# A change to a kernel

A Trainium2 kernel in raw Bass. Each change is traced through the code before it is run; then its result is given, and at the end why.

## The inputs

From the reference program:

~~~python
D_MODEL = 1024
BATCH = 1
SEQ = 512
DEPTH = 1
DEC_BATCH = 8
DEC_SEQ = 16
PAST_LEN = 256
CHUNK = 64
WINDOW = 128
N_BACK = WINDOW // CHUNK
ATTN_WIDTH = D_MODEL // 2
HEAD_DIM = 64
N_HEADS = ATTN_WIDTH // HEAD_DIM
N_KV_HEADS = 2
Q_PER_KV = N_HEADS // N_KV_HEADS
KV_WIDTH = N_KV_HEADS * HEAD_DIM
SSM_WIDTH = D_MODEL - ATTN_WIDTH
SSM_GROUP = 16
SSM_GROUPS = SSM_WIDTH // SSM_GROUP
SSM_STATE = 64
PROJ_WIDTH = ATTN_WIDTH + 2 * KV_WIDTH + SSM_WIDTH
N_EXPERT_GROUPS = 4
EXPERTS_PER_GROUP = 8
N_EXPERTS = N_EXPERT_GROUPS * EXPERTS_PER_GROUP
TOP_K = 2
D_EXPERT = D_MODEL // 2
EPS = 1e-6
NEG = -1e30
kernel_name = 'hymba_swa_sink_s5_hmoe_stream_step'
~~~

The reference program's inputs, by name, type and shape:

~~~text
x_prompt: float32 [1, 512, 1024]
x_sample: float32 [8, 16, 1024]
cache_k: float32 [1, 8, 128, 2, 64]
cache_v: float32 [1, 8, 128, 2, 64]
state_ssm_re: float32 [1, 8, 32, 64]
state_ssm_im: float32 [1, 8, 32, 64]
g_norm_mix: float32 [1, 1024]
w_in: float32 [1, 1024, 1280]
attn_sinks: float32 [1, 8]
ssm_a_re: float32 [1, 32, 64]
ssm_a_im: float32 [1, 32, 64]
ssm_log_dt: float32 [1, 32]
ssm_b_re: float32 [1, 32, 64, 16]
ssm_b_im: float32 [1, 32, 64, 16]
ssm_c_re: float32 [1, 32, 16, 64]
ssm_c_im: float32 [1, 32, 16, 64]
ssm_d: float32 [1, 512]
w_glu: float32 [1, 512, 512]
b_glu: float32 [1, 512]
g_attn_out: float32 [1, 512]
g_ssm_out: float32 [1, 512]
w_out: float32 [1, 1024, 1024]
g_norm_ffn: float32 [1, 1024]
w_router_group: float32 [1, 1024, 4]
b_router_group: float32 [1, 4]
w_router_expert: float32 [1, 1024, 32]
b_router_expert: float32 [1, 32]
w_exp_gate: float32 [1, 32, 1024, 512]
w_exp_up: float32 [1, 32, 1024, 512]
w_exp_down: float32 [1, 32, 512, 1024]
g_final: float32 [1024]
~~~

## The kernel

This version passes the check below. Parts that the changes do not touch are left out, as marked.

~~~python
from contextlib import ExitStack
import numpy as np
import concourse.bass as bass
from concourse import mybir
F32 = mybir.dt.float32
BF16 = mybir.dt.bfloat16
I32 = mybir.dt.int32
U32 = mybir.dt.uint32
ALU = mybir.AluOpType
ACT = mybir.ActivationFunctionType
AX = mybir.AxisListType
P = 128
D = 1024
SEQ = 512
NB, LS = 8, 16
TOK = SEQ + NB * LS
NT = TOK // P
KD = D // P
HD = 64
NKV, QPK = 2, 4
WIN = 128
NK = WIN + LS
G, GC, NS = 32, 16, 64
R = G // 2
T = 8
NC = TOK // T
NCP = SEQ // T
W = 512
GB = W // P
PROJ = 1280
NE, NEG_G, EPG, DE = 32, 4, 8, 512
NR = NEG_G + NE
TT = 64
KH = DE // P
TILES_MAX = 2 * TOK // TT + NE
EPS = 1e-6
SCALE = HD ** -0.5
OP_PAIR = (0, 1, 2, 0, 2, 1, 2, 1, 2, 1)
TABLES = 2 * R + 4 * R * GC + 2 * R * NB
MASKED = -1e30
NO_ROW = 4096.0
MAGIC = 1.5 * 2.0 ** 23
TWO_PI = (6.28125, 0.0019350051879882812, 3.019916050561733e-07)
def build(nc, a, o):
    with ExitStack() as ctx:
        def sb(name, shape, dt=F32):
            return ctx.enter_context(nc.sbuf_tensor(name, shape, dt))
        def sem(name):
            return ctx.enter_context(nc.semaphore(name))
        slot = [sb(f"slot{i}", [P, 12288]) for i in range(2)]
# ... lines 51 to 61 left out
                   for i in range(3)]
        w_u = slot[1][:, 0:4096].rearrange("p (k n) -> p k n", k=KD)
        w_qkv = slot[1][:, 4096:10240].rearrange("p (k n) -> p k n", k=KD)
        w_att = slot[1][:, 4096:8192].rearrange("p (k n) -> p k n", k=GB)
        w_ssm = slot[1][:, 0:4096].rearrange("p (k n) -> p k n", k=GB)
        w_glu = slot[1][:, 8192:10240].rearrange("p (k n) -> p k n", k=GB)
        rot = [slot[1][:, 8192 + 1024 * i:9216 + 1024 * i].rearrange("p (r n) -> p r n", r=R)
               for i in range(2)]
        kern = slot[1][:, 0:4096].rearrange("p (g m) -> p g m", g=G)
        decay = slot[0][:, 3072:4096].rearrange("p (r n) -> p r n", r=R)
        x_t = reg_h.rearrange("p (k t) -> p k t", k=KD)
        spare = slot[0][:, 2560:3584]
        states = reg_h[:, 0:2560].rearrange("p (r i n) -> p r i n", r=R, i=2)
# ... lines 75 to 87 left out
        resid = reg_f.rearrange("p (i n) -> p i n", i=NT)
# ... lines 89 to 117 left out
        before = sb("before", [P, P])
# ... lines 119 to 130 left out
        stat = sb("stat", [P, 8, NT])
# ... lines 132 to 134 left out
        both, place, le_m = [kv_f[:, 640 + 160 * n:800 + 160 * n].rearrange("p (i e) -> p i e", i=NT)
                             for n in range(3)]
# ... lines 137 to 170 left out
        pp = [ctx.enter_context(nc.psum_tensor(f"pair{i}", [P, 2, 512], F32)) for i in range(4)]
# ... lines 172 to 184 left out
        u_scr = nc.dram_tensor("u_scr", [W, T, NC], F32).ap()
        y_scr = nc.dram_tensor("y_scr", [W, T, NC], F32).ap()
        resid_scr = nc.dram_tensor("resid_scr", [TOK, D], F32).ap()
        hf_scr = nc.dram_tensor("hf_scr", [2 * TOK, DE], F32).ap()
        y_scr2 = nc.dram_tensor("y_scr2", [4 * TOK + P, DE], F32).ap()
        names = """
# ... lines 191 to 196 left out
            y_out_done y_stored y_in gelu_done glu_ps sig_done mix_done mixsq_done sc_ps neg_done
            exp_done norm_done pt_ps pt_out av_ps av_sq attn_done attn_z vnew_in states_out cache_out
            ssq_ps rs_act rs_done op_ps op_out ffn_sq ffn_done xf_tr xf_out lg_ps lg_out route_act
            pair_done place_ps pos_done mixsum_done weighed resid_kept resid_back down_part sel_ready
            xt_ready xt_copied gu_ready sg_ready h_ready ht_ready ht_copied y_ready
            y_copied fin_out fin_sq fin_ms fin_sqrt fin_done sc_read base_step place_ready rows_done
            pow_ready ffn_ms ffn_sqrt fin_ss diag_done summed sq_sum rot_done w_r_done lg_read""".split()
        names += [f"{n}_in{q}" for n, held in (("gate", 4), ("up", 3), ("down", 3)) for q in range(held)]
        names += [f"got{i}" for i in range(NT)]
        s = {n: sem(n) for n in names}
        gate_in, up_in, down_in = [[s[f"{n}_in{q}"] for q in range(held)]
                                   for n, held in (("gate", 4), ("up", 3), ("down", 3))]
        got_in = [s[f"got{i}"] for i in range(NT)]
        def logits(i):
            return pp[3][:, 1, 256:256 + NR] if i == 2 else pp[3][:, 0, NR * i:NR * i + NR]
        block = ctx.enter_context(nc.Block())
        def tiles_of(eng, e):
            first = eng.value_load(first_i[0:1, bass.ds(e, 1)], min_val=0, max_val=TILES_MAX - 1)
            end = eng.value_load(first_i[0:1, bass.ds(e + 1, 1)], min_val=1, max_val=TILES_MAX)
            return first, end
        gate_v, up_v, down_v = a["w_exp_gate"], a["w_exp_up"], a["w_exp_down"]
        @block.sync
        def _(sp):
# ... lines 220 to 230 left out
            sp.wait_ge(s["proj_ps"], 6)
            sp.dma_start(w_att, a["w_out"][:, 0:GB]).then_inc(s["in_w_att"], 16)
            for b in range(GB):
                sp.wait_ge(s["u_out"], b + 1)
# ... lines 235 to 256 left out
            sp.wait_ge(s["streams_ready"], 1)
            sp.dma_start(resid[:, 0:2], rows_of(a["x_rows"])[:, 0:2]).then_inc(s["in_resid"], 16)
            sp.wait_ge(s["conv_in"], 16 * T)
            sp.dma_start(w_ssm, a["w_out"][:, GB:KD]).then_inc(s["out_w"], 16)
            sp.wait_ge(s["states_done"], 3)
            sp.dma_start(w_glu, a["w_glu"].rearrange("(k p) n -> p k n", p=P)).then_inc(s["out_w"], 16)
            for b in range(NB):
                sp.dma_start(v_new[:, b, :], kv_row[LS * b:LS * b + LS, NT - 1, P:256]).then_inc(s["vnew_in"], 16)
            sp.wait_ge(s["y_out_done"], 8)
            ys = y_scr.rearrange("(g c) t n -> t c g n", c=GC)
            for t in range(T):
# ... lines 268 to 271 left out
            sp.dma_start(o["state_sample"], h_dec[:]).then_inc(s["states_out"], 16)
            def load_gate(g, e):
                sp.dma_start(gate_m[g], gate_v[e]).then_inc(gate_in[g], 16)
            def load_up(q, e):
                sp.dma_start(up_m[q], up_v[e]).then_inc(up_in[q], 16)
            def load_down(q, e):
                sp.dma_start(down_m[q], down_v[e]).then_inc(down_in[q], 16)
            sp.wait_ge(s["y_ps"], 8)
            load_gate(0, 0)
            load_up(0, 0)
            load_down(0, 0)
            hf_rows = hf_scr.rearrange("(i p h) n -> i p (h n)", p=P, h=2)
            sp.wait_ge(s["av_ps"], NT)
            sp.dma_start(resid[:, 2:NT], rows_of(a["x_rows"])[:, 2:NT]).then_inc(s["in_resid"], 16)
            sp.dma_start(w_r, a["w_router"].rearrange("(p k) n -> p k n", k=KD)).then_inc(s["in_rows"], 16)
            sp.dma_start(gf[:], a["g_norm_ffn"].rearrange("o (p k) -> (o p) k", k=KD)).then_inc(s["in_rows"], 16)
            sp.dma_start(g_ffn[:], a["g_norm_ffn"].to_broadcast((P, D))).then_inc(s["in_rows"], 16)
            sp.dma_start(g_fin[:], a["g_final"].to_broadcast((P, D))).then_inc(s["in_rows"], 16)
            sp.wait_ge(s["glu_ps"], GB)
            sp.dma_start(down_m[1][:, 0:2048], down_v[1][:, 0:2048]).then_inc(s["down_part"], 16)
            sp.wait_ge(s["op_ps"], NT)
            load_up(1, 1)
            for i in range(NT - 1):
                sp.wait_ge(s["op_out"], NT + i + 1)
                sp.dma_start(rows_of(resid_scr)[:, i], resid[:, i, :]).then_inc(s["resid_kept"], 16)
                sp.wait_ge(s["ffn_done"], i + 1)
                sp.dma_start(hf_rows[i], hf[i]).then_inc(s["hf_kept"], 16)
            sp.wait_ge(s["op_ps"], 2 * NT)
            load_gate(1, 1)
            load_gate(2, 2)
            sp.wait_ge(s["op_out"], 2 * NT)
            sp.dma_start(rows_of(resid_scr)[:, NT - 1], resid[:, NT - 1, :]).then_inc(s["resid_kept"], 16)
            sp.wait_ge(s["ffn_done"], NT)
            sp.dma_start(hf_rows[NT - 1], hf[NT - 1]).then_inc(s["hf_kept"], 16)
# ... lines 306 to 314 left out
            def load_expert(n, e, more):
                done = sp.value_load(first_i[0:1, bass.ds(e - 2, 1)], min_val=1, max_val=TILES_MAX)
                sp.wait_ge(s["gu_ready"], done)
                load_up(n % 3, e)
                if more:
                    load_gate((n + 1) % 4, e + 1)
                sp.wait_ge(s["y_ready"], done)
                load_down(n % 3, e)
# ... lines 323 to 329 left out
            sp.wait_ge(s["y_ready"], done)
            sp.dma_start(resid, rows_of(resid_scr)).then_inc(s["resid_back"], 16)
            y_rows = y_scr2[0:4 * TOK].rearrange("(i p k h) n -> i p k (h n)", p=P, k=2, h=2)
            sp.wait_ge(s["rows_done"], 1)
# ... lines 334 to 344 left out
            def step(ins):
                steps[0] += 1
                ins.then_inc(s["pool_step"], 1)
                pool.wait_ge(s["pool_step"], steps[0])
# ... lines 349 to 386 left out
            pool.sem_inc(s["pow_ready"], 1)
# ... lines 388 to 421 left out
            def gather():
                pool.sem_inc(s["row_asked"], 1)
                pool.indirect_dma_start(xrow, None, hf_scr, bass.IndirectOffsetOnAxis(row_u[:], 0),
                                        bounds_check=2 * TOK - 1, oob_is_err=False).then_inc(s["row_in"], 16)
            pool.sem_inc(s["sel_ready"], 1)
            pool.sem_inc(s["xt_ready"], 1)
            def put_rows():
                pool.sem_inc(s["row_asked"], 1)
                pool.indirect_dma_start(y_scr2, bass.IndirectOffsetOnAxis(y_now[:], 0), y_out, None,
                                        bounds_check=4 * TOK + P - 1, oob_is_err=False).then_inc(s["y_kept"], 16)
# ... lines 432 to 487 left out
        def _(pe):
# ... lines 489 to 491 left out
            def project(n):
                t = pp[n % 2] if n < 6 else pp[2]
                if n == 6:
                    pe.wait_ge(s["in_w_u"], 16)
                elif n >= 2:
                    pe.wait_ge(s["proj_out"], n - 1 if n < 6 else n)
                for k in range(KD):
                    if n == 0 and k % 2 == 0:
                        pe.wait_ge(s["xg_done"], k // 2 + 1)
                    pe.matmul(t[:, 0, :], columns[n][:, k, :], x_t[:, k, 0:SEQ], start=k == 0, stop=k == KD - 1)
                    ins = pe.matmul(t[:, 1, 0:P], columns[n][:, k, :], x_t[:, k, SEQ:TOK],
                                    start=k == 0, stop=k == KD - 1)
                ins.then_inc(s["proj_ps"], 1)
# ... lines 505 to 518 left out
            def chunk_sums(h):
                q, i = h // 2, h % 2
                if h >= 2:
                    pe.wait_ge(s["sum_out"], h - 1)
                for j in range(4):
                    r = 4 * q + j
                    for m in range(2):
                        ins = pe.matmul(pp[2][HD * m:HD * m + HD, i, NC * j:NC * j + NC],
                                        sum_w[:, r, i, HD * m:HD * m + HD], u_c[:, 2 * r + m, :],
                                        start=True, stop=True)
                ins.then_inc(s["sum_ps"], 1)
# ... lines 530 to 543 left out
            def ssm_out(q):
                if q >= 1:
                    pe.wait_ge(s["y_out_done"], 2 * q)
                for j in range(4):
                    r = 4 * q + j
                    out = [pp[2][:, m, NC * j:NC * j + NC] for m in range(2)]
                    for m in range(2):
                        pe.matmul(out[m], conv_w[:, 2 * r + m, :], u_c[:, 2 * r + m, :], start=True, stop=False)
                    for i in range(2):
                        for m in range(2):
                            rows = slice(HD * m, HD * m + HD)
                            ins = pe.matmul(out[m], out_tab[rows, r, i].rearrange("p t c -> p (t c)"),
                                            states[rows, r, i, :], start=False, stop=i == 1)
                            if j == 3 and i == 1:
                                ins.then_inc(s["y_ps"], 1)
            def turn_kv():
                pe.wait_ge(s["proj_out"], 6)
                for n, (x, i) in enumerate([(v_t, i) for i in range(NT)] + [(k_t, NT - 2), (k_t, NT - 1)]):
                    ins = pe.transpose(pp[3][:, n // 4, P * (n % 4):P * (n % 4) + P], x[:, P * i:P * i + P], ident[:])
                ins.then_inc(s["kv_ps"], 1)
            def scores(n):
                m, hp = n // 2, n % 2
# ... lines 566 to 578 left out
            def turn_probs(n):
                m = n // 2
                pe.wait_ge(s["norm_done"], n + 1)
                pe.wait_ge(s["proj_out"], 6)
                if n >= 1:
                    pe.wait_ge(s["pt_out"], n)
                pr = soft[n % 3].rearrange("p (h n) -> p h n", h=QPK)
                for kt in range(0 if m else 1, 2):
                    for h in range(QPK):
                        ins = pe.transpose(pp[1][:, kt, P * h:P * h + P], pr[:, h, P * kt:P * kt + P], ident[:])
                ins.then_inc(s["pt_ps"], 1)
            def weighted(m):
                pe.wait_ge(s["pt_out"], 2 * m + 2)
                if m >= 1:
                    pe.wait_ge(s["attn_done"], m)
                first = 0 if m else 1
                for kt in range(first, 2):
                    for v in range(NKV):
                        ins = pe.matmul(pp[3][HD * v:HD * v + HD, 0, :],
                                        kv_row[:, m - 1 + kt, P + HD * v:P + HD * v + HD],
                                        turned[kt][:, 512 * v:512 * v + 512], start=kt == first, stop=kt == 1)
                ins.then_inc(s["av_ps"], 1)
            def squares(m):
                pe.wait_ge(s["av_sq"], m + 1)
                if m == NT - 1:
                    pe.wait_ge(s["rs_done"], 1)
                sq = rstd_row if m == NT - 1 else av_sqr
                for h in range(QPK):
                    ins = pe.matmul(pp[3][:, 1, m:m + 1], sq[:, P * h:P * h + P], ones[:, 0:1],
                                    start=h == 0, stop=h == QPK - 1)
                ins.then_inc(s["ssq_ps"], 1)
            def out_project(t, n):
                i, m = t % NT, t // NT
                left = (attn_t, mix_t)[m]
                if n == 0 and t >= 2:
                    earlier = [u + 1 for u in range(t) if OP_PAIR[u] == OP_PAIR[t]]
                    if earlier:
                        pe.wait_ge(s["op_out"], earlier[-1])
                for k in range(GB):
                    ins = pe.matmul(pp[OP_PAIR[t]][:, n, :], left[:, k, P * i:P * i + P],
                                    (w_att, w_ssm)[m][:, k, 512 * n:512 * n + 512], start=k == 0, stop=k == GB - 1)
                if n == 1:
                    ins.then_inc(s["op_ps"], 1)
            pe.wait_ge(s["in_w_k"], 16)
            project(0)
            pe.wait_ge(s["sq_sum"], 1)
            pe.matmul(pp[2][:, 0, :], ones[:], x_sq[:, 0, 0:SEQ], start=True, stop=True)
            pe.matmul(pp[2][:, 1, 0:P], ones[:], x_sq[:, 0, SEQ:TOK], start=True, stop=True).then_inc(s["rstd_ps"], 1)
            pe.wait_ge(s["in_w_qkv"], 32)
# ... lines 628 to 660 left out
            pe.wait_ge(s["in_w_att"], 16)
            pe.wait_ge(s["attn_done"], 2)
            pe.wait_ge(s["sc_read"], 8)
            pe.wait_ge(s["pt_out"], 8)
# ... lines 665 to 668 left out
            pe.wait_ge(s["kern_out"], 8)
            pe.wait_ge(s["states_done"], 3)
            for q in range(4):
                ssm_out(q)
            pe.wait_ge(s["streams_ready"], 1)
            pe.wait_ge(s["in_attn"], 32)
            pe.wait_ge(s["op_out"], 2)
            for j in range(3):
                bs = range(3 * j, min(3 * j + 3, NB))
                if j == 2:
                    pe.wait_ge(s["y_out_done"], 8)
                    out_project(2, 0)
                    pe.wait_ge(s["exp_done"], 9)
                for b in bs:
                    ins = pe.matmul(pp[0][:, j % 2, NK * (b - 3 * j):NK * (b - 3 * j) + NK],
                                    q_z[:, b].rearrange("p v h t -> p (v h t)"), kd_t[:, b, :], start=True, stop=True)
                ins.then_inc(s["sc_ps"], 1)
            for j in range(3):
                bs = range(3 * j, min(3 * j + 3, NB))
                n = 8 + j
                pe.wait_ge(s["norm_done"], n + 1)
                pe.wait_ge(s["pt_out"], n)
                pr = soft[(8 + j) % 3][:, 0:3 * NK].rearrange("p (b n) -> p b n", b=3)
                for b in bs:
                    c = P * (b - 3 * j)
                    pe.transpose(pp[1][:, 0, c:c + P], pr[:, b - 3 * j, 0:WIN], ident[:])
                    ins = pe.transpose(pp[1][0:LS, 1, c:c + P], pr[:, b - 3 * j, WIN:NK], ident[:])
                ins.then_inc(s["pt_ps"], 1)
                if j == 1:
                    out_project(2, 1)
                pe.wait_ge(s["pt_out"], n + 1)
                if j == 0:
                    pe.wait_ge(s["attn_done"], NT - 1)
                    pe.wait_ge(s["vnew_in"], 16 * NB)
                for b in bs:
                    for v in range(NKV):
# ... lines 705 to 713 left out
            for n in range(GB):
                if n == 1:
                    squares(NT - 1)
                if n >= 2:
                    pe.wait_ge(s["sig_done"], n - 1)
                for k in range(GB):
                    if n == 0:
# ... lines 721 to 726 left out
            def router_turn(i):
                pe.wait_ge(s["op_out"], NT + i + 1)
                if i >= 1:
                    pe.wait_ge(s["xf_out"], i)
                for k in range(KD):
                    ins = pe.transpose(pp[0][:, k // 4, P * (k % 4):P * (k % 4) + P], resid[:, i, k:D:KD],
                                       ident[:])
                ins.then_inc(s["xf_tr"], 1)
            def router(i):
                pe.wait_ge(s["xf_out"], i + 1)
                xf = probs[:, i % 2].rearrange("p (k t) -> p k t", k=KD)
                if i == 0:
                    pe.wait_ge(s["w_r_done"], 1)
                elif i == 3:
                    pe.wait_ge(s["lg_read"], 1)
                to = logits(i)
                for k in range(KD):
                    ins = pe.matmul(to, xf[:, k, :], w_r[:, k, :],
                                    start=k == 0, stop=k == KD - 1)
                ins.then_inc(s["lg_ps"], 1)
            for t in range(3, 2 * NT):
                i = t - NT
                if t == 3:
                    pe.wait_ge(s["sig_done"], GB - 1)
                if i == 0:
                    pe.wait_ge(s["weighed"], GB)
                out_project(t, 0)
                if i >= 2:
                    router(i - 2)
                out_project(t, 1)
                if t == 3:
                    pe.wait_ge(s["mixsum_done"], 1)
                    for j in range(NT):
                        ins = pe.matmul(pp[3][:, 1, NT + j:NT + j + 1], mix_sq[:, 0, P * j:P * j + P],
                                        ones[:, 0:1], start=True, stop=True)
                    ins.then_inc(s["ssq_ps"], 1)
                if i >= 1:
# ... lines 764 to 777 left out
            def number():
                for i in range(NT):
                    ins = pe.matmul(idx, sel[:, i, :], tok_id[:, i, :], start=i == 0, stop=i == NT - 1)
                ins.then_inc(s["idx_ps"], 1)
            def turn():
                for c in range(4):
                    ins = pe.transpose(xtp[:, P * c:P * c + P], xrow[:, c:512:4], ident[:])
                ins.then_inc(s["xt_ready"], 1)
# ... lines 786 to 852 left out
        def _(act):
# ... lines 854 to 874 left out
            def bp_copy(h):
                act.wait_ge(s["bp_tr"], h + 1)
                act.copy(sum_w[:, 2 * h:2 * h + 2], pp[2][:, h % 2, :].rearrange("p (r i m) -> p r i m", r=2, i=2))\
                    .then_inc(s["bp_out"], 1)
            def sum_copy(h):
                q, i = h // 2, h % 2
                act.wait_ge(s["sum_ps"], h + 1)
                act.copy(sums[:, i, 4 * q:4 * q + 4, :],
                         pp[2][:, i, 0:4 * NC].rearrange("p (r n) -> p r n", r=4)).then_inc(s["sum_out"], 1)
            kv = kern[0:GC].rearrange("p (r m) n -> p r m n", m=2)
            def kern_copy(h):
                q, m = h // 2, h % 2
                act.wait_ge(s["kern_ps"], h + 1)
                act.copy(kv[:, 4 * q:4 * q + 4, m, :],
                         pp[2][0:GC, m, :].rearrange("p (r n) -> p r n", r=4)).then_inc(s["kern_out"], 1)
            uv = u_c.rearrange("p (r m) n -> p r m n", m=2)
            def ssm_copy(h):
                q, m = h // 2, h % 2
                act.wait_ge(s["y_ps"], h + 1)
                act.copy(uv[:, 4 * q:4 * q + 4, m, :],
                         pp[2][:, m, 0:4 * NC].rearrange("p (r n) -> p r n", r=4)).then_inc(s["y_out_done"], 1)
            def exps(n, rows, src):
                act.wait_ge(s["neg_done"], n + 1)
                act.activation(sm[:, n % 3, 4, 0:rows], sm[:, n % 3, 4, 0:rows], ACT.Exp)
                for h in range(rows):
                    dst, x = src(h)
                    ins = act.activation(dst, x, ACT.Exp, bias=sm[:, n % 3, 2, h:h + 1], scale=SCALE,
                                         accum_out=sm[:, n % 3, 3, h:h + 1])
                ins.then_inc(s["exp_done"], 1)
            def pt_copy(n):
                act.wait_ge(s["pt_ps"], n + 1)
                if n < 8:
                    for kt in range(0 if n >= 2 else 1, 2):
                        ins = act.copy(turned[kt].rearrange("p (v u n) -> p v u n", v=2, u=2)[:, :, n % 2],
                                       pp[1][:, kt, :].rearrange("p (v n) -> p v n", v=2))
                    ins.then_inc(s["pt_out"], 1)
                else:
                    w = P * min(3, NB - 3 * (n - 8))
                    act.copy(probs_t[:, 0:w], pp[1][:, 0, 0:w])
                    act.copy(probs_t[0:LS, 512:512 + w], pp[1][0:LS, 1, 0:w]).then_inc(s["pt_out"], 1)
            def unit(n):
                lo = 0 if n >= 2 else P
                pr = soft[n % 3].rearrange("p (h n) -> p h n", h=QPK)
                return lambda h: (pr[:, h, lo:256], pr[:, h, lo:256])
            def stream(j):
                pr = soft[(8 + j) % 3][:, 0:3 * NK].rearrange("p (b n) -> p b n", b=3)
                sc = pp[0][:, j % 2, 0:3 * NK].rearrange("p (b n) -> p b n", b=3)
                return lambda b: (pr[:, b, :], sc[:, b, :])
            def square_out(m):
                act.wait_ge(s["av_ps"], m + 1)
                if m >= 1:
                    act.wait_ge(s["ssq_ps"], m)
                act.activation(av_sqr, pp[3][:, 0, :], ACT.Square).then_inc(s["av_sq"], 1)
            def rs_root(n, part):
                act.wait_ge(s["rs_done"], n + 1)
                act.activation(part, part, ACT.Sqrt).then_inc(s["rs_act"], 1)
            exps(0, QPK, unit(0))
            exps(1, QPK, unit(1))
            for n in range(8):
                if n == 3:
                    act.wait_ge(s["u_stored"], 16 * GB)
                    act.wait_ge(s["rot_done"], 1)
                    for h in range(8):
                        bp_copy(h)
# ... lines 939 to 944 left out
                pt_copy(n)
                if n + 2 < 8:
                    exps(n + 2, QPK, unit(n + 2))
                if n % 2:
                    square_out(n // 2)
            rs_root(0, stat[:, 1, 0:NT - 1])
            for h in range(8):
                ssm_copy(h)
            for j in range(3):
                exps(8 + j, min(3, NB - 3 * j), stream(j))
                if j == 1:
                    pt_copy(8)
            pt_copy(9)
            pt_copy(10)
            act.wait_ge(s["y_in"], 16)
            for b in range(GB):
                act.activation(y_g[:, b], y_t[:, b], ACT.Gelu_apprx_tanh).then_inc(s["gelu_done"], 1)
            act.wait_ge(s["av_ps"], NT)
            act.wait_ge(s["ssq_ps"], NT - 1)
            act.activation(rstd_row[:, 0:512].rearrange("p (h b t) -> p b h t", h=QPK, b=NB),
                           pp[3][:, 0, :].rearrange("p (b h t) -> p b h t", b=NB, h=QPK), ACT.Square)\
                .then_inc(s["av_sq"], 1)
            rs_root(1, stat[:, 1, NT - 1:NT])
            def mix_square(n):
                act.wait_ge(s["mix_done"], n + 1)
                act.activation(mix_sq[:, n, :], mix_t[:, n, :], ACT.Square).then_inc(s["mixsq_done"], 1)
            for n in range(GB):
                act.wait_ge(s["glu_ps"], n + 1)
                act.activation(mix_sq[:, n, 0:512], pp[n % 2][:, 0, :], ACT.Sigmoid, bias=b_glu[:, n:n + 1])
                act.activation(mix_sq[:, n, 512:TOK], pp[n % 2][:, 1, 0:P], ACT.Sigmoid, bias=b_glu[:, n:n + 1])\
                    .then_inc(s["sig_done"], 1)
                if n >= 1:
                    mix_square(n - 1)
            mix_square(GB - 1)
            rs_root(2, stat[:, 2, :])
            def ffn_root(i):
                act.wait_ge(s["ffn_ms"], i + 1)
                act.activation(stat[:, 4, i:i + 1], stat[:, 4, i:i + 1], ACT.Sqrt).then_inc(s["ffn_sqrt"], 1)
            for i in range(NT):
                act.wait_ge(s["op_out"], NT + i + 1)
                act.activation(sums_f[:, 0:D], resid[:, i, :], ACT.Square, accum_out=stat[:, 3, i:i + 1])\
                    .then_inc(s["ffn_sq"], 1)
# ... lines 987 to 989 left out
                if i >= 2:
                    act.wait_ge(s["lg_ps"], i - 1)
                act.copy(probs[:, i % 2], pp[0][:].rearrange("p b n -> p (b n)")).then_inc(s["xf_out"], 1)
            ffn_root(NT - 1)
            act.wait_ge(s["lg_out"], 5)
# ... lines 995 to 1003 left out
            with act.Fori(0, NE) as e:
                first, end = tiles_of(act, e)
                with act.Fori(first, end) as w:
# ... lines 1007 to 1010 left out
                    act.wait_ge(s["ht_half"], w + 1)
                    act.copy(hid_t[:, 0:2], htp[0].rearrange("p (k t) -> p k t", k=2)).then_inc(s["htc_half"], 1)
                    act.wait_ge(s["ht_ready"], w + 1)
                    act.copy(hid_t[:, 2:4], htp[1].rearrange("p (k t) -> p k t", k=2)).then_inc(s["ht_copied"], 1)
                    act.wait_ge(s["y_ready"], w + 1)
                    act.wait_ge(s["y_kept"], 16 * w + 48)
                    act.copy(y_out, yp).then_inc(s["y_copied"], 1)
            for i in range(NT):
                if i in by_pe:
                    act.wait_ge(s["summed"], i // 2 + 1)
                else:
                    act.wait_ge(s["fin_sq"], i // 2 + 1)
                act.activation(fin[i], by_pe[i] if i in by_pe else resid[:, i, :], ACT.Square, accum_out=stat[:, 5, i:i + 1])\
                    .then_inc(s["fin_ss"], 1)
                act.wait_ge(s["fin_ms"], i + 1)
                act.activation(stat[:, 6, i:i + 1], stat[:, 6, i:i + 1], ACT.Sqrt).then_inc(s["fin_sqrt"], 1)
        @block.vector
        def _(dve):
            steps = [0]
            def step(ins):
                steps[0] += 1
                ins.then_inc(s["dve_step"], 1)
                dve.wait_ge(s["dve_step"], steps[0])
            tt, ts, stt = dve.tensor_tensor, dve.tensor_scalar, dve.scalar_tensor_tensor
            pv = lambda i: prep[:, i, :]
            def cmul(out, x, y, tmp):
                step(tt(tmp[0], x[0], y[0], ALU.mult))
                step(tt(tmp[1], x[1], y[1], ALU.mult))
                step(tt(out[0], tmp[0], tmp[1], ALU.subtract))
                step(tt(tmp[0], x[0], y[1], ALU.mult))
                step(tt(tmp[1], x[1], y[0], ALU.mult))
                step(tt(out[1], tmp[0], tmp[1], ALU.add))
            def unit_length(x, t0, t1):
                step(tt(t0, x[0], x[0], ALU.mult))
                step(tt(t1, x[1], x[1], ALU.mult))
                step(tt(t0, t0, t1, ALU.add))
                step(ts(t0, t0, -0.5, 1.5, ALU.mult, ALU.add))
                for c in x:
                    step(tt(c, c, t0, ALU.mult))
# ... lines 1050 to 1134 left out
            def step_table(i):
                t1, t2 = [x[:, 0:R * (T - 1) * GC].rearrange("p (r s c) -> p r s c", r=R, s=T - 1) for x in tab_tmp]
                pr, pi = [pw[:, n, 1:T, :].rearrange("p s r -> p r s").unsqueeze(3).to_broadcast([P, R, T - 1, GC])
                          for n in range(2)]
                br, bi = [bbar[:, n].unsqueeze(2).to_broadcast([P, R, T - 1, GC]) for n in range(2)]
                dve.tensor_copy(bp[:, :, i, T - 1, :], bbar[:, i])
                tt(t1, br, (pr, pi)[i], ALU.mult)
                step(tt(t2, bi, (pi, pr)[i], ALU.mult))
                step(tt(bp[:, :, i, 0:T - 1, :], t1, t2, (ALU.subtract, ALU.add)[i]))
# ... lines 1144 to 1178 left out
            def kv_rows():
                dve.wait_ge(s["kv_ps"], 1)
                in_rows = pp[3][:].rearrange("p b (j n) -> p (b j) n", j=4)
                dve.tensor_copy(kv_row[:, 0:4, P:256], in_rows[:, 0:4]).then_inc(s["kv_out"], 1)
                dve.tensor_copy(kv_row[:, 4, P:256], in_rows[:, 4]).then_inc(s["kv_out"], 1)
                dve.tensor_copy(kv_row[:, 3:5, 0:P], in_rows[:, 5:7]).then_inc(s["kv_out"], 1)
            def streams():
                dve.wait_ge(s["in_attn"], 32)
                dve.tensor_copy(kd_t[:, :, WIN:NK], k_t[:, SEQ:TOK].rearrange("p (b t) -> p b t", b=NB))
                dve.wait_ge(s["attn_z"], 1)
                for v in range(NKV):
                    rows = slice(HD * v, HD * v + HD)
                    ins = dve.tensor_copy(q_z[rows, :, v, :, :],
                                          q_t[rows, :, SEQ:TOK].rearrange("p h (b t) -> p b h t", b=NB))
                ins.then_inc(s["streams_ready"], 1)
# ... lines 1194 to 1220 left out
            def before_exp(n, rows, src, sink):
                mx, m, neg, es = [sm[:, n % 3, i, 0:rows] for i in (0, 1, 2, 4)]
                step(dve.tensor_reduce(mx, src, AX.X, ALU.max))
                if sink is None:
                    step(ts(m, mx, SCALE, sink_d, ALU.mult, ALU.max))
                    step(ts(es, m, -1.0, sink_d, ALU.mult, ALU.add))
                else:
                    pairs = lambda x: x.rearrange("p (v h) -> p v h", v=2)
                    step(stt(pairs(m), pairs(mx), SCALE, sink, ALU.mult, ALU.max))
                    step(tt(pairs(es), sink, pairs(m), ALU.subtract))
                ts(neg, m, -1.0, None, ALU.mult).then_inc(s["neg_done"], 1)
            def after_exp(n, rows, view):
                dve.wait_ge(s["exp_done"], n + 1)
                total, es, rd = [sm[:, n % 3, i, 0:rows] for i in (3, 4, 5)]
                step(tt(total, total, es, ALU.add))
                step(dve.reciprocal(rd, total))
                for h in range(rows):
                    ins = ts(view(h), view(h), rd[:, h:h + 1], None, ALU.mult)
                ins.then_inc(s["norm_done"], 1)
            def masked(n):
                m, hp = n // 2, n % 2
                lo = 0 if m else P
                pr = soft[n % 3].rearrange("p (h n) -> p h n", h=QPK)[:, :, lo:256]
                sc = pp[0][:].rearrange("p b (h n) -> p (b h) n", h=2)[:, :, lo:256]
                dve.wait_ge(s["sc_ps"], 2 * n + 2)
                if n >= 3:
                    dve.wait_ge(s["pt_ps"], n - 2)
                tt(pr, sc, mask[:, lo:256].unsqueeze(1).to_broadcast([P, QPK, 256 - lo]), ALU.add)\
                    .then_inc(s["sc_read"], 1)
                dve.wait_ge(s["sc_read"], n + 1)
                before_exp(n, QPK, pr, sink_row[:].rearrange("p (v u h) -> p v u h", v=2, u=2)[:, :, hp])
            def unit_out(n):
                lo = 0 if n >= 2 else P
                pr = soft[n % 3].rearrange("p (h n) -> p h n", h=QPK)
                after_exp(n, QPK, lambda h: pr[:, h, lo:256])
            def attn_out(m):
                dve.wait_ge(s["av_sq"], m + 1)
                src = pp[3][:, 0, :]
                if m < NT - 1:
                    dst = attn_t[:, :, P * m:P * m + P]
                    ins = tt(dst, src.rearrange("p (h t) -> p h t", h=QPK),
                       g_attn.unsqueeze(2).to_broadcast([P, QPK, P]), ALU.mult)
                else:
                    for h in range(QPK):
                        ins = ts(attn_t[:, h, SEQ:TOK].rearrange("p (b t) -> p b t", b=NB),
                           src.rearrange("p (b h t) -> p b h t", b=NB, h=QPK)[:, :, h, :],
                           g_attn[:, h:h + 1], None, ALU.mult)
                ins.then_inc(s["attn_done"], 1)
            def group_norm(n, part, sums_of):
                dve.wait_ge(s["ssq_ps"], (NT - 1, NT, NT + 1)[n])
                ts(part, sums_of, 1.0 / W, EPS, ALU.mult, ALU.add).then_inc(s["rs_done"], 1)
                dve.wait_ge(s["rs_act"], n + 1)
                step(dve.reciprocal(part, part))
            def op_out(t):
                i, m = t % NT, t // NT
                dve.wait_ge(s["op_ps"], t + 1)
                stt(resid[:, i, :], pp[OP_PAIR[t]][:].rearrange("p b n -> p (b n)"), stat[:, 1 + m, i:i + 1],
                    resid[:, i, :], ALU.mult, ALU.add).then_inc(s["op_out"], 1)
            dve.wait_ge(s["in_small"], 48)
            masked(0)
            kv_rows()
            proj_out(6)
            masked(1)
# ... lines 1284 to 1294 left out
                    dve.sem_inc(s["rot_done"], 1)
# ... lines 1296 to 1303 left out
            group_norm(0, stat[:, 1, 0:NT - 1], pp[3][:, 1, 0:NT - 1])
            dve.wait_ge(s["in_resid"], 16)
            op_out(0)
            op_out(1)
            def stream_in(j):
                nb = min(3, NB - 3 * j)
                n = 8 + j
                dve.wait_ge(s["sc_ps"], n + 9)
                sc = pp[0][:, j % 2, 0:nb * NK].rearrange("p (b n) -> p b n", b=nb)
                dve.wait_ge(s["pt_ps"], n - 2)
                before_exp(n, nb, sc, None)
            def stream_out(j):
                pr = soft[(8 + j) % 3][:, 0:3 * NK].rearrange("p (b n) -> p b n", b=3)
                after_exp(8 + j, min(3, NB - 3 * j), lambda b: pr[:, b, :])
            stream_in(0)
            stream_in(1)
            stream_out(0)
            stream_in(2)
            stream_out(1)
            stream_out(2)
            attn_out(NT - 1)
            group_norm(1, stat[:, 1, NT - 1:NT], pp[3][:, 1, NT - 1:NT])
            def weigh(n):
                dve.wait_ge(s["mixsq_done"], n + 1)
                ts(mix_t[:, n, :], mix_t[:, n, :], g_ssm[:, n:n + 1], None, ALU.mult).then_inc(s["weighed"], 1)
            for n in range(GB):
                dve.wait_ge(s["sig_done"], n + 1)
                tt(mix_t[:, n, :].rearrange("p (n t) -> p t n", t=T), y_g[:, n, :].rearrange("p (t n) -> p t n", t=T),
                   mix_sq[:, n, :].rearrange("p (t n) -> p t n", t=T), ALU.mult).then_inc(s["mix_done"], 1)
                if n >= 1:
                    weigh(n - 1)
            weigh(GB - 1)
            def ffn_norm(i):
                dve.wait_ge(s["ffn_sq"], i + 1)
                ts(stat[:, 4, i:i + 1], stat[:, 3, i:i + 1], 1.0 / D, EPS, ALU.mult, ALU.add).then_inc(s["ffn_ms"], 1)
                dve.wait_ge(s["ffn_sqrt"], i + 1)
                step(dve.reciprocal(stat[:, 4, i:i + 1], stat[:, 4, i:i + 1]))
                if i == NT - 1:
                    dve.wait_ge(s["hf_kept"], 16 * (NT - 1))
                stt(hf[i], resid[:, i, :], stat[:, 4, i:i + 1], g_ffn[:], ALU.mult, ALU.mult)\
                    .then_inc(s["ffn_done"], 1)
            dve.wait_ge(s["in_resid"], 32)
            dve.wait_ge(s["in_rows"], 64)
            tt(w_r, w_r, gf[:].unsqueeze(2).to_broadcast([P, KD, NR]), ALU.mult).then_inc(s["w_r_done"], 1)
            dve.memset(tiles_before[:, 0], 0.0)
            def route(lo, hi):
                r, n = slice(lo, hi), hi - lo
                bc = lambda x, m: x.unsqueeze(2).to_broadcast([P, n, m])
                dve.wait_ge(s["lg_ps"], hi)
                for i in range(lo, hi):
                    ins = stt(logit[:, i], logits(i), stat[:, 4, i:i + 1], b_r[:], ALU.mult, ALU.add)
                ins.then_inc(s["lg_read"], 1)
                dve.wait_ge(s["lg_read"], {0: 1, 2: 2, 3: 3}[lo])
                step(dve.tensor_copy(pad8[:, r, 0:NEG_G], logit[:, r, 0:NEG_G]))
                for i in range(lo, hi):
# ... lines 1359 to 1389 left out
                for i in range(lo, hi):
                    ins = tt(tiles_before[:, i + 1], tiles_before[:, i], both[:, i], ALU.add)
                    if i < NT - 1:
                        step(ins)
                if hi == NT:
                    ins.then_inc(s["pair_done"], 1)
            for t in range(2, 2 * NT):
                i, m = t % NT, t // NT
                if t == 3:
                    group_norm(2, stat[:, 2, :], pp[3][:, 1, NT:2 * NT])
                op_out(t)
                if m == 1:
                    dve.wait_ge(s["op_out"], t + 1)
                    if i == NT - 1:
                        route(2, 3)
                    ffn_norm(i)
                    if i == NT - 2:
# ... lines 1407 to 1413 left out
            def selection(place_of):
                tt(sel, iota_t[:].unsqueeze(1).to_broadcast([P, NT, P]),
                   place_of[:, 0].unsqueeze(2).to_broadcast([P, NT, P]), ALU.is_equal)
                stt(tok_id[:, :, 2], place_of[:, 1], 2.0, tok_4[:], ALU.mult, ALU.add).then_inc(s["sel_ready"], 1)
            def row_numbers(t):
                dve.wait_ge(s["idx_ps"], t + 1)
                if isinstance(t, int) and t == 0:
                    pass
                else:
                    dve.wait_ge(s["y_shift"], t)
                ts(y_new[:], pp[2][:, 0, 2:3], pp[2][:, 0, 3:4], half_y[:], ALU.add, ALU.add)
                ts(row_u[:], pp[2][:, 0, 0:1], pp[2][:, 0, 1:2], half_of[:], ALU.add, ALU.add)\
                    .then_inc(s["idx_ready"], 1)
# ... lines 1427 to 1437 left out
            def keep_xt(t):
                dve.wait_ge(s["xt_ready"], t + 2)
                dve.tensor_copy(xt_e, xtp.rearrange("p (c n) -> p c n", c=4)).then_inc(s["xt_copied"], 1)
            def select(t):
                dve.wait_ge(s["place_ready"], t + 1)
                dve.wait_ge(s["idx_ps"], t)
                selection(place_c)
# ... lines 1445 to 1467 left out
            def add_rows(i):
                dve.wait_ge(got_in[i], 16)
                for k in range(2):
                    ins = stt(resid[:, i, :], got[i][:, k], rt[:, 6 + k, i:i + 1], resid[:, i, :], ALU.mult, ALU.add)
                    if k == 0:
                        step(ins)
                ins.then_inc(s["fin_sq"], 1)
            def mean_square(i):
                dve.wait_ge(s["fin_ss"], i + 1)
                ts(stat[:, 6, i:i + 1], stat[:, 5, i:i + 1], 1.0 / D, EPS, ALU.mult, ALU.add).then_inc(s["fin_ms"], 1)
            def final_norm(i):
                dve.wait_ge(s["fin_sqrt"], i + 1)
                step(dve.reciprocal(stat[:, 6, i:i + 1], stat[:, 6, i:i + 1]))
                stt(fin[i], by_pe[i] if i in by_pe else resid[:, i, :], stat[:, 6, i:i + 1], g_fin[:], ALU.mult, ALU.mult)\
                    .then_inc(s["fin_done"], 1)
# ... lines 1483 to 1538 left out
_OUTS = {
# ... lines 1540 to 1543 left out
def kernel(**inputs):
# ... lines 1545 to 1548 left out
    a = {n: nc.dram_tensor(f"in_{n}", v.shape, mybir.dt.from_np(v.dtype), kind="ExternalInput").ap()
         for n, v in arrays.items()}
    o = {n: nc.dram_tensor(f"out_{n}", shape, F32, kind="ExternalOutput").ap() for n, shape in _OUTS.items()}
# ... lines 1552 to 1564 left out
~~~

## The check

Each version is built for the chip and then run in the instruction-level simulator with its race detector on. The run must end, and the outputs must be finite and agree with the reference within bounds. A version can fail by a data race, a semaphore race, a deadlock, NaN or inf, wrong values, a read of memory that it has not written, or a refusal by the build. The simulator fills memory that was never written with NaN and refuses most reads of bytes that still belong to an earlier tile. The race detector takes semaphore waits and drains, with what follows from them, as order. Queue order serves between TensorE's matmuls and transposes, except in the row-tile case below; on another engine it does not order a compute instruction's write after an earlier compute instruction's read, whatever the distance. It also counts as data races, when nothing orders them, two engines on one PSUM bank and 32-partition quadrant, reads included; two matmuls from different row tiles of one tiling mode into one bank and quadrant; and two Pool instructions in which different Q7 cores both read or both write the same 16 partitions, the cores being counted from each operand's start partition. A wait on an engine's compute instruction covers its earlier compute instructions. Most reads of SBUF or PSUM bytes last written under another tensor's name are refused, padding included.

## Change 1, to the kernel above

~~~diff
--- before.py
+++ after.py
@@ -35,7 +35,7 @@
 TILES_MAX = 2 * TOK // TT + NE
 EPS = 1e-6
 SCALE = HD ** -0.5
-OP_PAIR = (0, 1, 2, 0, 2, 1, 2, 1, 2, 1)
+OP_PAIR = (0, 1, 0, 1, 2, 1, 2, 1, 2, 1)
 TABLES = 2 * R + 4 * R * GC + 2 * R * NB
 MASKED = -1e30
 NO_ROW = 4096.0
@@ -65,6 +65,7 @@
         w_att = slot[1][:, 4096:8192].rearrange("p (k n) -> p k n", k=GB)
         w_ssm = slot[1][:, 0:4096].rearrange("p (k n) -> p k n", k=GB)
         w_glu = slot[1][:, 8192:10240].rearrange("p (k n) -> p k n", k=GB)
+        held = [slot[0][:, 1024 * i:1024 * i + 1024] for i in range(2)]
         rot = [slot[1][:, 8192 + 1024 * i:9216 + 1024 * i].rearrange("p (r n) -> p r n", r=R)
                for i in range(2)]
         kern = slot[1][:, 0:4096].rearrange("p (g m) -> p g m", g=G)
@@ -200,7 +201,7 @@
             pair_done place_ps pos_done mixsum_done weighed resid_kept resid_back down_part sel_ready
             xt_ready xt_copied gu_ready sg_ready h_ready ht_ready ht_copied y_ready
             y_copied fin_out fin_sq fin_ms fin_sqrt fin_done sc_read base_step place_ready rows_done
-            pow_ready ffn_ms ffn_sqrt fin_ss diag_done summed sq_sum rot_done w_r_done lg_read""".split()
+            pow_ready ffn_ms ffn_sqrt fin_ss diag_done summed sq_sum rot_done w_r_done lg_read held_done""".split()
         names += [f"{n}_in{q}" for n, held in (("gate", 4), ("up", 3), ("down", 3)) for q in range(held)]
         names += [f"got{i}" for i in range(NT)]
         s = {n: sem(n) for n in names}
@@ -277,7 +278,6 @@
             def load_down(q, e):
                 sp.dma_start(down_m[q], down_v[e]).then_inc(down_in[q], 16)
             sp.wait_ge(s["y_ps"], 8)
-            load_gate(0, 0)
             load_up(0, 0)
             load_down(0, 0)
             hf_rows = hf_scr.rearrange("(i p h) n -> i p (h n)", p=P, h=2)
@@ -287,6 +287,8 @@
             sp.dma_start(gf[:], a["g_norm_ffn"].rearrange("o (p k) -> (o p) k", k=KD)).then_inc(s["in_rows"], 16)
             sp.dma_start(g_ffn[:], a["g_norm_ffn"].to_broadcast((P, D))).then_inc(s["in_rows"], 16)
             sp.dma_start(g_fin[:], a["g_final"].to_broadcast((P, D))).then_inc(s["in_rows"], 16)
+            sp.wait_ge(s["op_out"], 4)
+            load_gate(0, 0)
             sp.wait_ge(s["glu_ps"], GB)
             sp.dma_start(down_m[1][:, 0:2048], down_v[1][:, 0:2048]).then_inc(s["down_part"], 16)
             sp.wait_ge(s["op_ps"], NT)
@@ -556,6 +558,11 @@
                                             states[rows, r, i, :], start=False, stop=i == 1)
                             if j == 3 and i == 1:
                                 ins.then_inc(s["y_ps"], 1)
+                    if q == 0 and j == 3:
+                        out_step(2, 0, 0)
+                    elif q >= 1:
+                        for d in range(5 * q - 4 + j, 5 * q - 3 + j + j // 3):
+                            out_step(2 + d // 8, d // 4 % 2, d % 4)
             def turn_kv():
                 pe.wait_ge(s["proj_out"], 6)
                 for n, (x, i) in enumerate([(v_t, i) for i in range(NT)] + [(k_t, NT - 2), (k_t, NT - 1)]):
@@ -607,18 +614,25 @@
                     ins = pe.matmul(pp[3][:, 1, m:m + 1], sq[:, P * h:P * h + P], ones[:, 0:1],
                                     start=h == 0, stop=h == QPK - 1)
                 ins.then_inc(s["ssq_ps"], 1)
-            def out_project(t, n):
+            def out_step(t, n, k):
                 i, m = t % NT, t // NT
                 left = (attn_t, mix_t)[m]
-                if n == 0 and t >= 2:
-                    earlier = [u + 1 for u in range(t) if OP_PAIR[u] == OP_PAIR[t]]
-                    if earlier:
-                        pe.wait_ge(s["op_out"], earlier[-1])
+                if n == 0 and k == 0:
+                    if t in (2, 3):
+                        pe.wait_ge(s["op_out"], t - 1)
+                        pe.wait_ge(s["attn_done"], t + 1)
+                    elif t == 4:
+                        pe.wait_ge(s["y_out_done"], 8)
+                        pe.wait_ge(s["attn_done"], NT)
+                    elif t >= 6:
+                        pe.wait_ge(s["op_out"], t - 1)
+                ins = pe.matmul(pp[OP_PAIR[t]][:, n, :], left[:, k, P * i:P * i + P],
+                                (w_att, w_ssm)[m][:, k, 512 * n:512 * n + 512], start=k == 0, stop=k == GB - 1)
+                if n == 1 and k == GB - 1:
+                    ins.then_inc(s["op_ps"], 1)
+            def out_project(t, n):
                 for k in range(GB):
-                    ins = pe.matmul(pp[OP_PAIR[t]][:, n, :], left[:, k, P * i:P * i + P],
-                                    (w_att, w_ssm)[m][:, k, 512 * n:512 * n + 512], start=k == 0, stop=k == GB - 1)
-                if n == 1:
-                    ins.then_inc(s["op_ps"], 1)
+                    out_step(t, n, k)
             pe.wait_ge(s["in_w_k"], 16)
             project(0)
             pe.wait_ge(s["sq_sum"], 1)
@@ -672,12 +686,10 @@
                 ssm_out(q)
             pe.wait_ge(s["streams_ready"], 1)
             pe.wait_ge(s["in_attn"], 32)
-            pe.wait_ge(s["op_out"], 2)
+            pe.wait_ge(s["held_done"], 1)
             for j in range(3):
                 bs = range(3 * j, min(3 * j + 3, NB))
                 if j == 2:
-                    pe.wait_ge(s["y_out_done"], 8)
-                    out_project(2, 0)
                     pe.wait_ge(s["exp_done"], 9)
                 for b in bs:
                     ins = pe.matmul(pp[0][:, j % 2, NK * (b - 3 * j):NK * (b - 3 * j) + NK],
@@ -688,14 +700,14 @@
                 n = 8 + j
                 pe.wait_ge(s["norm_done"], n + 1)
                 pe.wait_ge(s["pt_out"], n)
+                if j == 0:
+                    pe.wait_ge(s["held_done"], 2)
                 pr = soft[(8 + j) % 3][:, 0:3 * NK].rearrange("p (b n) -> p b n", b=3)
                 for b in bs:
                     c = P * (b - 3 * j)
                     pe.transpose(pp[1][:, 0, c:c + P], pr[:, b - 3 * j, 0:WIN], ident[:])
                     ins = pe.transpose(pp[1][0:LS, 1, c:c + P], pr[:, b - 3 * j, WIN:NK], ident[:])
                 ins.then_inc(s["pt_ps"], 1)
-                if j == 1:
-                    out_project(2, 1)
                 pe.wait_ge(s["pt_out"], n + 1)
                 if j == 0:
                     pe.wait_ge(s["attn_done"], NT - 1)
@@ -744,17 +756,15 @@
                     ins = pe.matmul(to, xf[:, k, :], w_r[:, k, :],
                                     start=k == 0, stop=k == KD - 1)
                 ins.then_inc(s["lg_ps"], 1)
-            for t in range(3, 2 * NT):
+            for t in range(4, 2 * NT):
                 i = t - NT
-                if t == 3:
-                    pe.wait_ge(s["sig_done"], GB - 1)
                 if i == 0:
                     pe.wait_ge(s["weighed"], GB)
                 out_project(t, 0)
                 if i >= 2:
                     router(i - 2)
                 out_project(t, 1)
-                if t == 3:
+                if t == 4:
                     pe.wait_ge(s["mixsum_done"], 1)
                     for j in range(NT):
                         ins = pe.matmul(pp[3][:, 1, NT + j:NT + j + 1], mix_sq[:, 0, P * j:P * j + P],
@@ -948,8 +958,14 @@
                 if n % 2:
                     square_out(n // 2)
             rs_root(0, stat[:, 1, 0:NT - 1])
+            def hold(i):
+                act.wait_ge(s["op_ps"], i + 3)
+                act.copy(held[i], pp[i][:].rearrange("p b n -> p (b n)")).then_inc(s["held_done"], 1)
             for h in range(8):
+                if h == 4:
+                    hold(0)
                 ssm_copy(h)
+            hold(1)
             for j in range(3):
                 exps(8 + j, min(3, NB - 3 * j), stream(j))
                 if j == 1:
@@ -964,7 +980,6 @@
             act.activation(rstd_row[:, 0:512].rearrange("p (h b t) -> p b h t", h=QPK, b=NB),
                            pp[3][:, 0, :].rearrange("p (b h t) -> p b h t", b=NB, h=QPK), ACT.Square)\
                 .then_inc(s["av_sq"], 1)
-            rs_root(1, stat[:, 1, NT - 1:NT])
             def mix_square(n):
                 act.wait_ge(s["mix_done"], n + 1)
                 act.activation(mix_sq[:, n, :], mix_t[:, n, :], ACT.Square).then_inc(s["mixsq_done"], 1)
@@ -976,6 +991,7 @@
                 if n >= 1:
                     mix_square(n - 1)
             mix_square(GB - 1)
+            rs_root(1, stat[:, 1, NT - 1:NT])
             rs_root(2, stat[:, 2, :])
             def ffn_root(i):
                 act.wait_ge(s["ffn_ms"], i + 1)
@@ -1273,8 +1289,11 @@
                 step(dve.reciprocal(part, part))
             def op_out(t):
                 i, m = t % NT, t // NT
-                dve.wait_ge(s["op_ps"], t + 1)
-                stt(resid[:, i, :], pp[OP_PAIR[t]][:].rearrange("p b n -> p (b n)"), stat[:, 1 + m, i:i + 1],
+                if t in (2, 3):
+                    dve.wait_ge(s["held_done"], t - 1)
+                else:
+                    dve.wait_ge(s["op_ps"], t + 1)
+                stt(resid[:, i, :], held[t - 2] if t in (2, 3) else pp[OP_PAIR[t]][:].rearrange("p b n -> p (b n)"), stat[:, 1 + m, i:i + 1],
                     resid[:, i, :], ALU.mult, ALU.add).then_inc(s["op_out"], 1)
             dve.wait_ge(s["in_small"], 48)
             masked(0)
@@ -1322,7 +1341,6 @@
             stream_out(1)
             stream_out(2)
             attn_out(NT - 1)
-            group_norm(1, stat[:, 1, NT - 1:NT], pp[3][:, 1, NT - 1:NT])
             def weigh(n):
                 dve.wait_ge(s["mixsq_done"], n + 1)
                 ts(mix_t[:, n, :], mix_t[:, n, :], g_ssm[:, n:n + 1], None, ALU.mult).then_inc(s["weighed"], 1)
@@ -1332,6 +1350,10 @@
                    mix_sq[:, n, :].rearrange("p (t n) -> p t n", t=T), ALU.mult).then_inc(s["mix_done"], 1)
                 if n >= 1:
                     weigh(n - 1)
+                if n == 1:
+                    dve.wait_ge(s["in_resid"], 32)
+                if n in (1, 2):
+                    op_out(n + 1)
             weigh(GB - 1)
             def ffn_norm(i):
                 dve.wait_ge(s["ffn_sq"], i + 1)
@@ -1342,7 +1364,6 @@
                     dve.wait_ge(s["hf_kept"], 16 * (NT - 1))
                 stt(hf[i], resid[:, i, :], stat[:, 4, i:i + 1], g_ffn[:], ALU.mult, ALU.mult)\
                     .then_inc(s["ffn_done"], 1)
-            dve.wait_ge(s["in_resid"], 32)
             dve.wait_ge(s["in_rows"], 64)
             tt(w_r, w_r, gf[:].unsqueeze(2).to_broadcast([P, KD, NR]), ALU.mult).then_inc(s["w_r_done"], 1)
             dve.memset(tiles_before[:, 0], 0.0)
@@ -1393,11 +1414,12 @@
                         step(ins)
                 if hi == NT:
                     ins.then_inc(s["pair_done"], 1)
-            for t in range(2, 2 * NT):
+            group_norm(1, stat[:, 1, NT - 1:NT], pp[3][:, 1, NT - 1:NT])
+            for t in range(4, 2 * NT):
                 i, m = t % NT, t // NT
-                if t == 3:
+                op_out(t)
+                if t == 4:
                     group_norm(2, stat[:, 2, :], pp[3][:, 1, NT:2 * NT])
-                op_out(t)
                 if m == 1:
                     dve.wait_ge(s["op_out"], t + 1)
                     if i == NT - 1:
~~~

### Trace

1. The hunks, in diff order.
 - `OP_PAIR`: t=2 moves from pair 2 to pair 0, t=3 from pair 0 to pair 1.
 - `held`: two views, slot[0] columns 0:1024 and 1024:2048. New semaphore `held_done`.
 - SP: `load_gate(0, 0)` moves behind `wait op_out >= 4`.
 - `ssm_out`: `out_step` calls are woven in, writing pp[0] and pp[1].
 - `out_project` is split into `out_step`, with a new wait table.
 - PE streams: `op_out >= 2` becomes `held_done >= 1`. The `y_out_done`/`out_project(2, 0)` pair and `out_project(2, 1)` go. `held_done >= 2` is added before the first transposes.
 - PE tail loop starts at t=4. `sig_done >= GB-1` goes. The mixsum matmuls into pp[3] bank 1 move from t=3 to t=4.
 - ACT: `hold(0)` before ssm_copy(4), `hold(1)` after ssm_copy(7). `rs_root(1)` moves behind `mix_square(GB - 1)`.
 - DVE: `op_out(2)` and `op_out(3)` read `held` inside the gate loop. `in_resid >= 32` moves there. `group_norm(1)` moves from before the loop to after `weigh(GB - 1)`. `group_norm(2)` moves to t=4.

2. Name `held`: does the existing `for n, held in (...)` clobber the list? Both uses are inside comprehensions, whose variables are local. The outer `held` survives.

3. Does the interleave cover each step once? q=0, j=3 gives d=0. q=1 gives 1, 2, 3, then range(4,6)=4,5. q=2 gives 6, 7, 8, then 9,10. q=3 gives 11, 12, 13, then 14,15. With t=2+d//8, n=d//4%2, k=d%4, d=7 ends t=2 (op_ps 3) at q=2, j=1, and d=15 ends t=3 (op_ps 4). Sixteen steps, each once. The accumulation groups of pp[2] and of pp[0]/pp[1] lie in different banks, so no `start` clears another open group's bits.

4. Can PE and ACT block each other here? PE enters ssm_out(2) on y_out_done >= 4, which ssm_copy 0 to 3 supply. ACT then sits in `hold(0)` on op_ps >= 3, which d=7 supplies without any further copy. ssm_copy(4) and (5) follow, so ssm_out(3) gets y_out_done 6. `hold(1)` gets op_ps 4 from d=15. No cycle.

5. d=0 waits op_out >= 1 and attn_done >= 3; d=8 waits op_out >= 2 and attn_done >= 4. DVE issues op_out(0) and op_out(1) after group_norm(0), which needs ssq_ps 4. In the earlier code PE waited op_out >= 2 right after ssm_out, with no squares in between, so squares(0..3) are issued before ssm_out. in_resid 16 needs only streams_ready and earlier SP work. The hidden scan part of DVE is left out; no printed line makes op_out(1) depend on ssm_out. The waits are reachable.

6. Pair reuse. t=2 writes pp[0] after op_out 1, the read of t=0. t=3 writes pp[1] after op_out 2. Stream scores into pp[0] wait held_done 1; transposes into pp[1] wait held_done 2. t=4 writes pp[2] after y_out_done 8. t=5 writes pp[1]: no wait in `out_step`, but `weighed >= GB` precedes it, and weigh(3) follows sig_done 4 through mix_done and mixsq_done. t=6..9 wait op_out 5..8, which are op_out(4..7), since DVE keeps the order 0,1,2,3,4,...; that covers each pair's last read. The removed `sig_done` wait guarded pp[0], which next takes router_turn(0) after op_out 6. These close.

7. `held` bytes. hold writes slot[0] 0:2048, op_out(2)/(3) wait held_done 1 and 2 before reading, and the gate load waits op_out 4. Who owned slot[0] 0:2048 before y_ps 8, when hold(0) now runs? The layout is partly left out; `decay` and `spare` start at 2560 or above. No printed line shows a live owner of 0:2048, and none excludes one; this remains unresolved.

8. SP: can `op_out >= 4` stall something op_out(3) needs? op_out(3) follows n=2 of the gate loop, needing w_glu, y_in and in_resid 32, all issued by SP earlier. No cycle.

9. Moved `group_norm(1)`. It reads PSUM: `ts(part, sums_of, 1.0 / W, EPS, ...)` with `pp[3][:, 1, NT - 1:NT]`, which is column 4 of pp[3] bank 1. Its producer is squares(NT-1), ssq_ps 5, and `group_norm` waits that. Who else touches that bank afterwards? PE at t=4 writes `pp[3][:, 1, NT + j:NT + j + 1]`, columns 5 to 9, same bank and all four quadrants, after `pe.wait_ge(s["mixsum_done"], 1)`. The Trainium skill's PSUM page says two engines on one bank and quadrant at once collide even on disjoint columns.

10. What orders the DVE read before the PE write? Before the change the read preceded every `mix_done` increment on DVE, and `step`/`rs_act` waits in group_norm completed it; mix_done leads to mixsq_done, and on to the mix sum. Now DVE runs tt(3) with mix_done 4, weigh(2), weigh(3), and only then the read. mixsq_done 4 needs mix_done 4 alone. No printed DVE or ACT line increments mixsum_done, so its producer is in the omitted part, apparently on Pool, and what it consumes, `mix_sq`, is ready at mixsq_done 4.

11. Could PE's other waits cover it? At t=4 they are y_out_done 8 and attn_done 5, both earlier. `weighed >= GB` is waited only at i=0, t=5, after the mixsum matmuls, and weigh(3) precedes the read anyway. rs_done >= 2 is waited by ACT only, in rs_root(1), after mix_square(3). PE's only rs_done wait is `>= 1`, in squares. The read waits ssq_ps 5, not 6, so the reverse order is not enforced either. Both sides start from mixsq_done 4: DVE through weigh(3), PE through the mix sum. Neither direction is ordered.

12. Does the new tail deadlock? rs_root(1) waits rs_done 2, issued by group_norm(1) after weigh(3), which needs mixsq_done 4, already given. group_norm(2) follows op_out(4), whose op_ps 5 precedes the mixsum matmuls. No cycle. The values of column 4 are not overwritten by columns 5 to 9, so the defect is one of ordering.

13. Weighing: the interleave, pair reuse and `held` handshakes close in the printed lines; the owner of slot[0] 0:2048 is unresolved. The unordered pair in steps 9 to 11 is present on every schedule: a DVE read and PE writes of pp[3] bank 1 in the same quadrants. The check counts that as a data race. An omitted wait of the mix sum on rs_done 2, or on something that follows it, would be a cover, and nothing printed points to one. The forecast is a PSUM bank race between group_norm(1) and the mixsum matmuls.

Verdict before the run: it fails with a data race (chance of passing: 10 in 100).

### Result

The version failed with a data race.

~~~text
PsumBankConflict: PSUM bank conflict (core 0): PE WRITE(pair3) and the earlier DVE READ(pair3) both use PSUM bank 7, partitions 0-31, and nothing orders them: the earlier instruction is DVE instruction #369 and engine PE is only synchronized with DVE instructions through #364.
Prior Instruction I-5340 : DVE TensorScalarPtr wait:S[ssq_ps]>=5 out=[dt.float32@stat_set+9:[[40, 128], [1, 1]]] in=[dt.float32@pair3_set+516:[[1024, 128], [1, 1]], 0.001953125, 0.000001] op0=AluOpType.mult reverse0=False op1=AluOpType.add reverse1=False apply_transpose=False is_tensor_scalar_addr=False is_scalar_tensor_tensor=False is_tensor_tensor_scan=False negate_second_output=False  update:S[rs_done]++1
Current Instruction I-1790 :  PE Matmult wait:S[mixsum_done]>=1 out=[dt.float32@pair3_set+517:[[1024, 128], [1, 1]]] in=[dt.float32@ones_set:[[128, 128], [1, 1]], dt.float32@band_set+5120:[[16384, 128], [1, 128]]] start_tensor_calc=True stop_tensor_calc=True tile_size=(128, 128) tile_position=(0, 0) 
~~~

## Trying a fix

Steps 9 to 11 found it: the DVE read at pair3 516, instruction #369, is group_norm(1); the PE write at 517 is the mixsum matmul with j=0. PE knows DVE only through #364. That matmul needs rs_done 2, which the read itself increments.

~~~diff
--- before.py
+++ after.py
@@ -766,4 +766,5 @@
                 out_project(t, 1)
                 if t == 4:
+                    pe.wait_ge(s["rs_done"], 2)
                     pe.wait_ge(s["mixsum_done"], 1)
                     for j in range(NT):
~~~

The increment to rs_done 2 sits on the read of column 4, so the mixsum matmuls follow it. DVE's last waits before that read are held_done 2, in_resid 32, sig_done 4, mixsq_done 4, in_rows 64 and ssq_ps 5, none of which needs these matmuls, so no cycle forms. The remaining risk is a second fault that the first one hid, chiefly the gate load into slot[0] or an omitted line of the tail. Chance of passing: 85 in 100.

The patched version passed the check.

The run confirms the order supplied: the added wait cures the race and keeps every other line of the change; it was not run on a chip. What it gives up is letting the mixsum matmuls start before `weigh(3)` and the moved read. Issuing only that `ts` before the last `mix_done` increment would likely serve too, through the left-out producer of `mixsum_done`; the whole `group_norm(1)` there would deadlock, since `rs_act` 2 now follows `mix_square(GB - 1)`.

## Why change 1 failed

The deciding rule, bank by quadrant and not address, is in the check and the Trainium skill's PSUM page. By that page, a chip overlapping the two raises `PSUM_COLLISION` and the reader can get wrong data; whether they overlap in time there was not run. In the kernel before the change the read preceded every `mix_done`, so the chain to `mixsum_done` likely covered it, its last link being left out.

The trace in hindsight. Steps 9 to 11 decided it and hold: same bank, and no wait of PE that covers the moved read.

Step 10 rests on a guess for the unprinted producer of `mixsum_done` ("apparently on Pool"), and step 13 kept an unseen `rs_done` wait open; the message settles that no such cover exists. Step 5 relied on left-out scan code.

Step 7's doubt over who owned slot[0] 0:2048 is settled for the checker by the patched version, which keeps `held` and passes.

Step 12's claim of no deadlock in the tail also fits that pass.

To carry over. When a PSUM read is moved later on its engine, list every other engine's access to that bank and quadrant, other columns included, and recheck the order of each against the read. An access that comes after the read must follow, directly or through other engines, a semaphore raised by the read or by a later compute instruction of its engine, or behind a wait or drain that covers the read; for one that comes before it, the read must wait.
